# Two layers of gated FFN and three mixers: RWKV, gated delta, attention

A Trainium2 kernel in Tile, and a series of changes to it. Each change is traced through the code, then its result is given.

The kernel keeps the 256 × 1024 activation in SBUF as two 128-partition slices of one tile and runs two layers, each an `ffn`, a `mixers` and a second `ffn`. `unit` holds weight blocks in `raw` tiles 1040 columns wide and splits them on ScalarE and VectorE into `hi` and `lo` parts; `mm3` and `proj_f` sum three partial products per block in PSUM. `mixers` normalises the activation, steps through the generators `rwkv`, `gdn` and `att`, collects their outputs in the four tiles of `self.yo`, and lets `down` multiply these with the output weights and add the result to `self.x`. The tiles of `s4` and `sm` come from the pool `mp` under tags named after size classes, such as `c16` or `c1040`, so tiles of one class share slots. The semaphores are derived from the recorded tile accesses, and a tile's first write waits until its tag has a free slot.

## The inputs

The reference program's inputs, by name, type and shape:

~~~text
x: float32 [1, 256, 1024]
ffn_norm: float32 [2, 2, 1024]
ffn_w_gate: float32 [2, 2, 1024, 2816]
ffn_w_up: float32 [2, 2, 1024, 2816]
ffn_w_down: float32 [2, 2, 2816, 1024]
mix_norm: float32 [2, 1024]
w_in: float32 [2, 1024, 3280]
w_out: float32 [2, 1024, 1024]
att_q_norm: float32 [2, 64]
att_k_norm: float32 [2, 64]
rwkv_mu: float32 [2, 896]
rwkv_w0: float32 [2, 256]
rwkv_w_up: float32 [2, 32, 256]
rwkv_a0: float32 [2, 256]
rwkv_a_up: float32 [2, 32, 256]
rwkv_g_up: float32 [2, 64, 256]
rwkv_k_k: float32 [2, 256]
rwkv_k_a: float32 [2, 256]
rwkv_r_k: float32 [2, 4, 64]
rwkv_gn_w: float32 [2, 256]
rwkv_gn_b: float32 [2, 256]
rwkv_v0: float32 [1, 256]
rwkv_v_down: float32 [1, 256, 32]
rwkv_v_up: float32 [1, 32, 256]
gdn_conv: float32 [2, 4, 768]
gdn_a_log: float32 [2, 4]
gdn_dt_bias: float32 [2, 4]
gdn_o_norm: float32 [2, 64]
~~~

## The kernel

This version passes the check below. Parts that the changes do not touch are left out, as marked.

~~~python
import math
from contextlib import ExitStack
import numpy as np
import concourse.bass as bass
import concourse.tile as tile
from concourse import mybir
F32 = mybir.dt.float32
F32R = mybir.dt.float32r
AF = mybir.ActivationFunctionType
OP = mybir.AluOpType
AX = mybir.AxisListType
L = 256
D = 1024
FF = 2816
UNIT = 1040
SKEW = 3
BR = 3
BH = 5
TMM = "tp"
BMM = 8
BTP = 8
ORDER = ""
NS4 = 18
NS1 = 10
NS2 = 11
S4 = 1040
NEG = -1.0e30
SEL = -3.0e38
_C = {}
_n = 0
for _name, _w in (("ident", 128), ("si", 32), ("m1t", 32), ("m2", 32), ("m4", 32), ("m8", 32), ("m16", 32),
# ... lines 32 to 35 left out
NC_CONST = _n
_P = {}
_n = 0
for _name, _w in (("mu", 7), ("w0", 2), ("a0", 2), ("kk", 2), ("ka", 2), ("rk", 2), ("v0", 2), ("conv", 24),
                  ("qn", 64), ("qns", 64), ("kn", 64), ("kns", 64), ("gnw", 256), ("gnb", 256), ("on", 64),
                  ("dtb", 4), ("alog", 4), ("lup", 256), ("vdn", 64), ("vup", 256)):
    _P[_name] = (_n, _w)
    _n += _w
NC_PAR = _n
def make_consts():
    c = np.zeros((128, NC_CONST), np.float32)
    def put(name, a):
        o, w = _C[name]
        c[:, o:o + w] = np.asarray(a, np.float32).reshape(128, w)
# ... lines 50 to 70 left out
    put("cos", cos.reshape(2, 128, 64).transpose(1, 0, 2))
    put("sin", sin.reshape(2, 128, 64).transpose(1, 0, 2))
    put("hsel", (i[:, None] // 64) == np.arange(2)[None, :])
    put("pwr", np.broadcast_to([-0.5] * 4 + [0.5] * 4, (128, 8)))
    return c
def _cls(n):
    for c in (16, 32, 65, 130, 260, 520, 1040):
        if n <= c:
            return c
class K:
    def __init__(self, ctx, tc, I, out):
        self.tc, self.nc, self.I, self.out = tc, tc.nc, I, out
        nc = tc.nc
        self.V, self.A, self.G, self.T = nc.vector, nc.scalar, nc.gpsimd, nc.tensor
        pool = lambda n: ctx.enter_context(tc.tile_pool(name=n))
        self.cp = pool("cp")
        self.xp = pool("xp")
        self.wp = pool("wp")
        self.mp = pool("mp")
        self.ps = ctx.enter_context(tc.tile_pool(name="ps", space=bass.MemoryType.PSUM))
        per = self.cp.tile([128, 2 * D + NC_CONST + 2 * L + 128], F32, name="per")
        self.x = [per[:, t * D:(t + 1) * D] for t in range(2)]
        o = 2 * D + NC_CONST
        self.cn = per[:, 2 * D:o]
        self.vfirst = per[:, o:o + 2 * L].rearrange("p (b t) -> p b t", b=2)
        self.zero = per[:, o + 2 * L:]
        nc.scalar.dma_start(self.cn, I["consts"])
        self.pp = {}
        for t in range(2):
            nc.sync.dma_start(self.x[t], I["x"][t * 128:(t + 1) * 128, :])
        self.ident = self.c("ident")
    def c(self, name):
        o, w = _C[name]
        return self.cn[:, o:o + w]
    def p(self, l, name):
        o, w = _P[name]
        return self.pp[l][:, o:o + w]
    def mm(self, name="mm"):
        return self.ps.tile([128, 512], F32, tag=name, name=name)
    def tp(self, name="tp"):
        return self.ps.tile([128, 512], F32, tag=name, name=name)
    def s4(self, shape, name, dt=F32):
        n = math.prod(shape)
        assert n <= S4
        t = self.mp.tile([128, _cls(n)], dt, tag=f"c{_cls(n)}", name=name)[:, :n]
        if len(shape) == 1:
            return t
        names = "abcd"[:len(shape)]
        return t.rearrange(f"p ({' '.join(names)}) -> p {' '.join(names)}", **dict(zip(names, shape)))
    def sm(self, shape, name, bufs=2):
        n = math.prod(shape)
        t = self.mp.tile([128, _cls(n)], F32, tag=f"c{_cls(n)}", name=name)[:, :n]
        if len(shape) == 1:
            return t
        names = "abcd"[:len(shape)]
        return t.rearrange(f"p ({' '.join(names)}) -> p {' '.join(names)}", **dict(zip(names, shape)))
    def unit(self, parts, nk, cols):
        raw = self.wp.tile([128, UNIT], F32, tag="raw", name="raw", bufs=BR)
        rv = raw[:, :nk * cols].rearrange("p (k c) -> p k c", k=nk)
        o = 0
        for ap in parts:
# ... lines 132 to 134 left out
        hi = self.wp.tile([128, UNIT], F32R, tag="hi", name="hi", bufs=BH)
        lo = self.wp.tile([128, UNIT], F32R, tag="lo", name="lo", bufs=BH)
        n = nk * cols
        self.A.copy(hi[:, :n], raw[:, :n])
        self.V.tensor_tensor(lo[:, :n], raw[:, :n], hi[:, :n].bitcast(F32), op=OP.subtract)
        return (hi[:, :n].rearrange("p (k c) -> p k c", k=nk), lo[:, :n].rearrange("p (k c) -> p k c", k=nk))
    def units(self, parts, K, per):
        cols = sum(p.shape[1] for p in parts)
        res = []
        for k0 in range(0, K, per):
            k1 = min(K, k0 + per)
            h, l = self.unit([p[k0 * 128:k1 * 128, :] for p in parts], k1 - k0, cols)
            for k in range(k0, k1):
                res.append((h[:, k - k0, :], l[:, k - k0, :]))
        return res
    def mm3(self, ps, x, w, first, last):
        T = self.T
        T.matmul(ps, lhsT=x[0], rhs=w[0], start=first, stop=False)
        T.matmul(ps, lhsT=x[0], rhs=w[1], start=False, stop=False)
        T.matmul(ps, lhsT=x[1], rhs=w[0], start=False, stop=last)
    def split(self, hi, lo, src):
        self.A.copy(hi, src)
        self.V.tensor_tensor(lo, src, hi.bitcast(F32), op=OP.subtract)
    def norm_prep(self, g):
        gb = self.s4([D], "gb")
        self.nc.sync.dma_start(gb, bass.AP(tensor=g.tensor, offset=g.offset, ap=[[0, 128], [1, D]]))
        xh = self.xp.tile([128, 8, L], F32R, name="xh", tag="xh")
        xl = self.xp.tile([128, 8, L], F32R, name="xl", tag="xl")
        return gb, xh, xl
    def norm(self, t, prep):
        gb, xh, xl = prep
        V, A, G, T = self.V, self.A, self.G, self.T
        xt = self.x[t]
        xn = self.s4([D], "xn")
        ss = self.xp.tile([128, 2], F32, name="ss", tag="ss")
        A.activation(xn, xt, AF.Square, accum_out=ss[:, 0:1])
        V.tensor_scalar(ss[:, 0:1], ss[:, 0:1], 1.0 / D, 1e-6, op0=OP.mult, op1=OP.add)
        G.tensor_tensor(ss[:, 1:2], ss[:, 0:1], self.c("pwr")[:, 0:1], op=OP.pow)
        for n in range(2):
            sl = slice(n * 512, (n + 1) * 512)
            V.scalar_tensor_tensor(xn[:, sl], xt[:, sl], ss[:, 1:2], gb[:, sl], op0=OP.mult, op1=OP.mult)
            tp = self.tp()
            for k in range(4):
                T.transpose(tp[:, k * 128:(k + 1) * 128], xn[:, n * 512 + k * 128:n * 512 + (k + 1) * 128], self.ident)
            self.split(xh[:, n * 4:n * 4 + 4, t * 128:(t + 1) * 128], xl[:, n * 4:n * 4 + 4, t * 128:(t + 1) * 128],
                       tp.rearrange("p (k c) -> p k c", k=4))
    def down(self, lhs, w_ap, KC, scale):
        acc = [[self.mm() for n in range(2)] for t in range(2)]
        us = []
        def go(k, t):
            h, l = us[k]
            for n in range(2):
                sl = slice(n * 512, (n + 1) * 512)
                self.mm3(acc[t][n], lhs(k, t), (h[:, sl], l[:, sl]), k == 0, k == KC - 1)
        for k in range(KC):
            us += self.units([w_ap[k * 128:(k + 1) * 128, :]], 1, 1)
            if k < KC - SKEW:
                for t in range(2):
                    go(k, t)
        for t in range(2):
            for k in range(KC - SKEW, KC):
                go(k, t)
            for n in range(2):
                sl = slice(n * 512, (n + 1) * 512)
                self.V.scalar_tensor_tensor(self.x[t][:, sl], acc[t][n], scale, self.x[t][:, sl], op0=OP.mult, op1=OP.add)
    def ffn(self, l, f):
        I, V, A, T = self.I, self.V, self.A, self.T
# ... lines 202 to 204 left out
        _, xh, xl = prep
        wg, wu, wd = I["ffn_w_gate"][l, f], I["ffn_w_up"][l, f], I["ffn_w_down"][l, f]
        hh, hl = [], []
        for c0 in range(0, FF, 512):
            cw = min(512, FF - c0)
            nb = cw // 128
            per = 1024 // cw
            ug = self.units([wg[:, c0:c0 + cw]], 8, per)
            uu = self.units([wu[:, c0:c0 + cw]], 8, per)
            ht = self.s4([4, L], "hth", F32R)
            lt = self.s4([4, L], "htl", F32R)
            hh.append(ht)
            hl.append(lt)
            for t in range(2):
                ts = slice(t * 128, (t + 1) * 128)
                pg, pu = self.mm()[:, :cw], self.mm()[:, :cw]
                for ps, u in ((pg, ug), (pu, uu)):
                    for k in range(8):
                        self.mm3(ps, (xh[:, k, ts], xl[:, k, ts]), u[k], k == 0, k == 7)
                sg = self.sm([512], "sg")[:, :cw]
                A.activation(sg, pg, AF.Silu)
                V.tensor_tensor(sg, sg, pu, op=OP.mult)
                tp = self.tp()
                for b in range(nb):
                    T.transpose(tp[:, b * 128:(b + 1) * 128], sg[:, b * 128:(b + 1) * 128], self.ident)
                self.split(ht[:, :nb, ts], lt[:, :nb, ts], tp[:, :cw].rearrange("p (k c) -> p k c", k=nb))
        def lhs(k, t):
            c, b = divmod(k, 4)
            ts = slice(t * 128, (t + 1) * 128)
            return hh[c][:, b, ts], hl[c][:, b, ts]
        self.down(lhs, wd, FF // 128, 0.5)
    def proj_f(self, w, c0, n, xn, sink):
        _, xh, xl = xn
        T = self.T
        us = self.units([w[:, c0:c0 + n]], 8, 1024 // n)
        ps = self.mm()
        for b in range(n // 128):
            o = ps[:, b * L:(b + 1) * L]
            for k in range(8):
                h, l = us[k][0][:, b * 128:(b + 1) * 128], us[k][1][:, b * 128:(b + 1) * 128]
                T.matmul(o, lhsT=h, rhs=xh[:, k, :], start=k == 0, stop=False)
                T.matmul(o, lhsT=h, rhs=xl[:, k, :], start=False, stop=False)
                T.matmul(o, lhsT=l, rhs=xh[:, k, :], start=False, stop=k == 7)
        sink(ps[:, :n * 2].rearrange("p (b t) -> p b t", t=L))
    def proj_t(self, parts, xn, sink):
        _, xh, xl = xn
        cols = sum(p.shape[1] for p in parts)
        us = self.units(parts, 8, UNIT // cols)
        for t in range(2):
            ts = slice(t * 128, (t + 1) * 128)
            ps = self.mm()[:, :cols]
            for k in range(8):
                self.mm3(ps, (xh[:, k, ts], xl[:, k, ts]), us[k], k == 0, k == 7)
            sink(t, ps)
    def inverse(self, lt, res):
        V, A, G, T = self.V, self.A, self.G, self.T
        bdt = self.sm([4, 128], "bdt")
        G.memset(bdt, 0.0)
        bc = lambda m, w: self.c(m)[:, None, :].to_broadcast([128, 4, w])
        S, ST = self.sm([4, 32], "S"), self.sm([4, 32], "ST")
        flat = lambda ap: ap.rearrange("p h c -> p (h c)")
        blk = [slice(q * 32, (q + 1) * 32) for q in range(4)]
        for r in blk:
            V.tensor_tensor(ST[r], lt[r, :, r], self.c("m1t")[r, None, :].to_broadcast([32, 4, 32]), op=OP.mult)
        V.tensor_tensor(ST, ST, bc("si", 32), op=OP.add)
        V.transpose(flat(S), flat(ST))
        yield
        for b in (2, 4, 8, 16):
            ps = self.tp()[:, :128].rearrange("p (h c) -> p h c", h=4)
# ... lines 274 to 276 left out
            X = self.sm([4, 32], "X")
            V.tensor_tensor(X, ps, bc(f"m{b}", 32), op=OP.mult)
            yield
            ps = self.tp()[:, :128].rearrange("p (h c) -> p h c", h=4)
            for h in range(4):
# ... lines 282 to 285 left out
            S = S2
# ... lines 287 to 291 left out
        X = self.sm([4, 32], "X")
# ... lines 293 to 315 left out
        X = self.sm([4, 64], "X64")
# ... lines 317 to 326 left out
    def solve(self, inv, R, name):
        ps = self.tp()[:, :256].rearrange("p (h c) -> p h c", h=4)
        for h in range(4):
            self.T.matmul(ps[:, h, :], lhsT=inv[:, h, :], rhs=R[:, h, :], start=True, stop=True)
        W = self.sm([4, 64], name + "W")
        self.A.copy(W, ps)
        return W
    def y_out(self, t, y, k0, n):
        tp = self.tp()
        for b in range(n):
            self.T.transpose(tp[:, b * 128:(b + 1) * 128], y[:, b * 128:(b + 1) * 128], self.ident)
        h, l = self.yo[k0 // 4]
        ts = slice(t * 128, (t + 1) * 128)
        k = k0 % 4
        self.split(h[:, k:k + n, ts], l[:, k:k + n, ts], tp[:, :n * 128].rearrange("p (k c) -> p k c", k=n))
    def rwkv(self, l, w, xn):
        V, A, G, T = self.V, self.A, self.G, self.T
        P = lambda n: self.p(l, n)
# ... lines 345 to 366 left out
        V.tensor_scalar(lt[64:128], lt[64:128], 0.5, 0.5, op0=OP.mult, op1=OP.add)
        def lora(lhs, rhs, out, bias):
            ps = self.tp()
            for b in range(2):
                T.matmul(ps[:, b * L:(b + 1) * L], lhsT=lhs(b), rhs=rhs, start=True, stop=True)
            for b in range(2):
                A.activation(out[:, b, :], ps[:, b * L:(b + 1) * L], AF.Tanh, bias=hp[:, bias + b:bias + b + 1], scale=0.5)
# ... lines 374 to 466 left out
        V.scalar_tensor_tensor(kbt[:, 0].rearrange("p (h c) -> p h c", h=4), tp[:, 0:256].rearrange("p (h c) -> p h c", h=4),
                               -1.0, rb[:, 0:4][:, :, None].to_broadcast([128, 4, 64]), op0=OP.mult, op1=OP.mult)
        A.copy(kbt[:, 1], tp[:, 256:512])
        zb = None
        for t in range(2):
            ts = slice(t * 128, (t + 1) * 128)
            vv = vtt[:, t]
            def out(i, terms):
                ps = self.tp()
                for b in range(2):
                    if t:
                        T.matmul(ps[:, b * 128:(b + 1) * 128], lhsT=ar[:, b, t, i, :], rhs=zb[:, b, :], start=True, stop=False,
                                 skip_group_check=True)
                    for h in (2 * b, 2 * b + 1):
                        c = slice(h * 64, (h + 1) * 64)
                        for n, (m, x) in enumerate(terms):
                            T.matmul(ps[:, c], lhsT=m[:, h, i * 128:(i + 1) * 128], rhs=x[:, c], start=not t and n == 0,
                                     stop=n + 1 == len(terms), skip_group_check=True)
                return ps
            ps = out(0, [(mk[t], vv)])
            R = self.sm([4, 64], "rR")
            A.copy(R.rearrange("p h c -> p (h c)"), ps[:, 0:256])
            W = self.solve(inv[t], R, "r")
            Wf = W.rearrange("p h c -> p (h c)")
# ... lines 491 to 502 left out
                zb = zn
            y = self.sm([4, 64], "ry")
            st = self.sm([4, 6], "rst")
            mv = self.sm([4, 2], "rmv")
            for h in range(4):
                V.bn_stats(st[:, h, :], ps[:, h * 64:(h + 1) * 64])
                V.bn_aggr(mv[:, h, :], st[:, h, :])
            V.tensor_scalar(mv[:, :, 1:2], mv[:, :, 1:2], 64e-5, None, op0=OP.add)
            G.tensor_tensor(mv[:, :, 1], mv[:, :, 1], self.c("pwr")[:, 0:4], op=OP.pow)
            for h in range(4):
                V.tensor_scalar(y[:, h, :], ps[:, h * 64:(h + 1) * 64], mv[:, h, 0:1], mv[:, h, 1:2],
                                op0=OP.subtract, op1=OP.mult)
            yf = y.rearrange("p h c -> p (h c)")
            V.tensor_tensor(yf, yf, P("gnw"), op=OP.mult)
            V.tensor_tensor(yf, yf, P("gnb"), op=OP.add)
            for h in range(4):
                V.scalar_tensor_tensor(y[:, h, :], vv[:, h * 64:(h + 1) * 64], rb[:, 8 + t * 4 + h:9 + t * 4 + h], y[:, h, :],
                                       op0=OP.mult, op1=OP.add)
            ps = self.tp()
            T.matmul(ps[:, 0:256], lhsT=lt[64:128, ts], rhs=lup[64:128, :], start=True, stop=True)
            V.tensor_tensor(yf, yf, ps[:, 0:256], op=OP.mult)
            self.y_out(t, yf, 4, 2)
            yield
    def gdn(self, l, w, xn):
        V, A, G, T = self.V, self.A, self.G, self.T
        P = lambda n: self.p(l, n)
# ... lines 529 to 532 left out
        for q, dst in ((0, qk), (1, vv)):
            n = 4 - 2 * q
            G.memset(pg[q][:, :, 0:3], 0.0)
            for j in range(0, n, 2):
                self.proj_f(w, 2248 + (q * 4 + j) * 128, 256, xn, lambda ps: A.copy(pg[q][:, j:j + 2, 3:], ps))
            for j in range(n):
                s = lambda i: cw[:, (q * 4 + j) * 4 + i:(q * 4 + j) * 4 + i + 1]
                A.activation(dst[:, j, :], pg[q][:, j, 3:], AF.Copy, scale=s(3))
                for i in range(3):
                    V.scalar_tensor_tensor(dst[:, j, :], pg[q][:, j, i:i + L], s(i), dst[:, j, :], op0=OP.mult, op1=OP.add)
            for j in range(0, n, 2):
                th = self.sm([2, L], "th")
                A.activation(th, dst[:, j:j + 2], AF.Tanh)
                V.scalar_tensor_tensor(dst[:, j:j + 2], th, 1.0, dst[:, j:j + 2], op0=OP.add, op1=OP.mult)
            yield
        zo = self.sm([2, 4, 64], "zo", 1)
        ba = self.sm([2, 8], "ba", 1)
        zt = self.sm([4, 64], "zt")
        def sink(t, ps):
            zf = zo[:, t].rearrange("p h c -> p (h c)")
            tf = zt.rearrange("p h c -> p (h c)")
            A.activation(zf, ps[:, 0:256], AF.Copy, scale=0.5)
            A.activation(tf, ps[:, 0:256], AF.Tanh, scale=0.5)
            V.tensor_copy(ba[:, t, :], ps[:, 256:264])
            V.scalar_tensor_tensor(zf, tf, 1.0, zf, op0=OP.add, op1=OP.mult)
            V.tensor_tensor(zo[:, t], zo[:, t], P("on")[:, None, :].to_broadcast([128, 4, 64]), op=OP.mult)
        self.proj_t([w[:, 3016:3280]], xn, sink)
        yield
        sp = self.sm([8, 8], "sp", 1)
        be, xx, ab, u, s1, s2, pl, gg = [sp[:, i].rearrange("p (t h) -> p t h", t=2) for i in range(8)]
        bc = lambda ap: ap[:, None, :].to_broadcast([128, 2, 4])
        A.activation(be, ba[:, :, 0:4], AF.Tanh, scale=0.5)
        V.tensor_scalar(be, be, 0.5, 0.5, op0=OP.mult, op1=OP.add)
        V.tensor_tensor(xx, ba[:, :, 4:8], bc(P("dtb")), op=OP.add)
        A.activation(ab, xx, AF.Abs)
        A.activation(u, ab, AF.Exp, scale=-1.0)
        V.tensor_scalar(s1, u, 2.0, None, op0=OP.add)
        V.reciprocal(s1, s1)
        V.tensor_tensor(s1, s1, u, op=OP.mult)
        V.tensor_tensor(s2, s1, s1, op=OP.mult)
        V.tensor_scalar(pl, s2, 1.0 / 17, None, op0=OP.mult)
        for n in (15, 13, 11, 9, 7, 5, 3):
            V.scalar_tensor_tensor(pl, pl, 1.0 / n, s2, op0=OP.add, op1=OP.mult)
        V.scalar_tensor_tensor(pl, pl, 1.0, s1, op0=OP.add, op1=OP.mult)
        V.tensor_scalar(pl, pl, 2.0, None, op0=OP.mult)
        V.scalar_tensor_tensor(gg, xx, 0.0, pl, op0=OP.max, op1=OP.add)
        ea = self.sm([4], "ea")
        A.activation(ea, P("alog"), AF.Exp)
        V.scalar_tensor_tensor(gg, gg, -1.0, bc(ea), op0=OP.mult, op1=OP.mult)
        sq = self.s4([4, L], "gsq")
        A.activation(sq, qk, AF.Square)
        ps = self.tp()
        for t in range(2):
            for j in range(4):
                T.matmul(ps[:, t * 8 + j * 2:t * 8 + j * 2 + 2], lhsT=sq[:, j, t * 128:(t + 1) * 128], rhs=self.c("hsel"),
                         start=True, stop=True)
            T.matmul(ps[:, 16 + t * 4:20 + t * 4], lhsT=self.c("incl"), rhs=gg[:, t, :], start=True, stop=True)
            T.matmul(ps[:, 24 + t * 4:28 + t * 4], lhsT=self.c("gt"), rhs=gg[:, t, :], start=True, stop=True)
        nr = self.sm([4, 2, 8], "nr", 1)
        sse, pw, rc, eg = nr[:, 0], nr[:, 1], nr[:, 2], nr[:, 3]
        V.tensor_scalar(sse.rearrange("p t h -> p (t h)"), ps[:, 0:16], 1e-6, None, op0=OP.add)
        G.tensor_tensor(pw, sse, self.c("pwr")[:, None, :].to_broadcast([128, 2, 8]), op=OP.pow)
        V.reciprocal(rc[:, :, 4:8], sse[:, :, 4:8])
        A.activation(eg.rearrange("p t h -> p (t h)"), ps[:, 16:32], AF.Exp)
# ... lines 597 to 605 left out
        for t in range(2):
            ts = slice(t * 128, (t + 1) * 128)
            dd = [None, self.sm([4, 128], f"dd{t}")]
            dd[0] = self.sm([4, 128], f"de{t}")
            G.tensor_tensor(dd[0], self.c("incl")[:, None, :].to_broadcast([128, 4, 128]),
                            gg[:, t, :][:, :, None].to_broadcast([128, 4, 128]), op=OP.mult)
            ps = self.tp()
            T.matmul(ps, lhsT=self.c("gt"), rhs=dd[0].rearrange("p h c -> p (h c)"), start=True, stop=True)
            A.activation(dd[1].rearrange("p h c -> p (h c)"), ps, AF.Exp)
            G.tensor_tensor(dd[1], dd[1], self.c("incl")[:, None, :].to_broadcast([128, 4, 128]), op=OP.mult)
            tp = self.tp()
            for b in range(2):
                T.transpose(tp[:, b * 128:(b + 1) * 128], vv[:, b, ts], self.ident)
            V.tensor_tensor(vt[:, t], tp[:, 0:256].rearrange("p (h c) -> p h c", h=4),
                            pw[:, t, 4:8][:, :, None].to_broadcast([128, 4, 64]), op=OP.mult)
            m = self.s4([4, 2, 128], f"mg{t}")
            pp = [self.tp(), self.tp()]
# ... lines 623 to 625 left out
                    T.matmul(pp[i][:, b * 256:(b + 1) * 256], lhsT=qk[pr, 2 + b, ts], rhs=qk[pr, b:4:2, ts], start=True, stop=True)
            for h in range(4):
                b, i = divmod(h, 2)
                V.scalar_tensor_tensor(m[:, h], pp[i][:, b * 256:(b + 1) * 256].rearrange("p (q c) -> p q c", q=2),
                                       cs[:, t, h:h + 1], dd[1][:, h, :][:, None, :].to_broadcast([128, 2, 128]),
                                       op0=OP.mult, op1=OP.mult)
            mg.append(m)
            yield
            yield from self.inverse(m[:, :, 1, :], inv)
        tp = self.tp()
        for b in range(2):
            T.transpose(tp[:, b * 128:(b + 1) * 128], qk[:, 2 + b, 0:128], self.ident)
        kt = self.sm([4, 64], "gkt", 1)
        V.tensor_tensor(kt, tp[:, 0:256].rearrange("p (h c) -> p h c", h=4),
                        kc[:, :, None].to_broadcast([128, 4, 64]), op=OP.mult)
        kf = kt.rearrange("p h c -> p (h c)")
        zb = None
        for t in range(2):
            ts = slice(t * 128, (t + 1) * 128)
            R = vt[:, t]
            if t:
# ... lines 647 to 651 left out
                R = self.sm([4, 64], "gR", 1)
# ... lines 653 to 656 left out
                V.tensor_tensor(qz, ps[:, 256:512].rearrange("p (h c) -> p h c", h=4),
                                eG[:, 0, 1, :][:, :, None].to_broadcast([128, 4, 64]), op=OP.mult)
            W = self.solve(inv[t], R, "g")
            Wf = W.rearrange("p h c -> p (h c)")
            if t == 0:
# ... lines 662 to 666 left out
                V.tensor_tensor(zb, ps[:, 0:256].rearrange("p (b c) -> p b c", b=2),
                                self.c("hm")[:, None, :].to_broadcast([128, 2, 128]), op=OP.mult)
            ps = self.tp()[:, 0:256].rearrange("p (h c) -> p h c", h=4)
            for h in range(4):
# ... lines 671 to 674 left out
            else:
                A.copy(u, ps)
            s2 = self.sm([4, 64], "gs2")
            A.activation(s2, u, AF.Square)
# ... lines 679 to 685 left out
            V.tensor_tensor(ss[:, 0], ss[:, 0], ss[:, 1], op=OP.mult)
            V.tensor_tensor(u, u, ss[:, 0][:, :, None].to_broadcast([128, 4, 64]), op=OP.mult)
            V.tensor_tensor(u, u, zo[:, t], op=OP.mult)
            self.y_out(t, u.rearrange("p h c -> p (h c)"), 6, 2)
            yield
    def att(self, l, w, xn):
        V, A, G, T = self.V, self.A, self.G, self.T
        P = lambda n: self.p(l, n)
        rt = self.sm([4, 2, 64], "rt", 1)
        cos = self.c("cos").rearrange("p (t c) -> p t c", t=2)
        sin = self.c("sin").rearrange("p (t c) -> p t c", t=2)
        for i, (a, b) in enumerate((("cos", "qn"), ("sin", "qns"), ("cos", "kn"), ("sin", "kns"))):
            G.tensor_tensor(rt[:, i], self.c(a).rearrange("p (t c) -> p t c", t=2),
                            P(b)[:, None, :].to_broadcast([128, 2, 64]), op=OP.mult)
        def rope(dst, src, c, s, n, tmp):
            bc = lambda ap, w: ap[:, None, :].to_broadcast([128, n, w]) if len(src.shape) == 3 else \
                ap[:, None, None, :].to_broadcast([128, src.shape[1], src.shape[2], w])
            i = (slice(None),) * (len(src.shape) - 1)
            lo, hi = i + (slice(0, 32),), i + (slice(32, 64),)
            V.tensor_tensor(tmp[lo], src[hi], bc(s[:, 0:32], 32), op=OP.mult)
            V.tensor_tensor(tmp[hi], src[lo], bc(s[:, 32:64], 32), op=OP.mult)
            V.tensor_tensor(dst, src, bc(c, 64), op=OP.mult)
            V.tensor_tensor(dst, dst, tmp, op=OP.add)
        kv = [self.sm([328], f"kv{t}") for t in range(2)]
        kT = self.sm([2, L], "kT", 1)
        wi = self.sm([2, 8], "wi", 1)
        def sink_kv(t, ps):
            A.copy(kv[t], ps)
            kk = kv[t][:, 0:128].rearrange("p (g c) -> p g c", g=2)
            tm = self.sm([2, 64], "ktm")
            ss = self.sm([2, 2], "kss")
            A.activation(tm, kk, AF.Square)
            V.tensor_reduce(ss[:, 0], tm, axis=AX.X, op=OP.add)
            V.tensor_scalar(ss[:, 0], ss[:, 0], 1.0 / 64, 1e-6, op0=OP.mult, op1=OP.add)
            G.tensor_tensor(ss[:, 1], ss[:, 0], self.c("pwr")[:, 0:2], op=OP.pow)
            kr = self.sm([4, 64], "kr")
            rope(kr[:, 0:2], kk, rt[:, 2, t], rt[:, 3, t], 2, tm)
            V.tensor_tensor(kr[:, 0:2], kr[:, 0:2], ss[:, 1][:, :, None].to_broadcast([128, 2, 64]), op=OP.mult)
            ki = kv[t][:, 256:320][:, None, :]
            tm2 = self.sm([2, 64], "ktm")
            rope(kr[:, 2:3], ki, cos[:, t], sin[:, t], 1, tm2[:, 0:1])
            V.tensor_copy(kr[:, 3:4], kr[:, 2:3])
            tp = self.tp()
            for i in range(2):
                T.transpose(tp[:, i * 128:(i + 1) * 128], kr[:, 2 * i:2 * i + 2].rearrange("p g c -> p (g c)"), self.ident)
            A.copy(kT[:, :, t * 128:(t + 1) * 128], tp[:, 0:256].rearrange("p (i c) -> p i c", i=2))
            V.tensor_scalar(wi[:, t], kv[t][:, 320:328], 8 ** -0.5 * 64 ** -0.5, None, op0=OP.mult)
        self.proj_t([w[:, 512:768], w[:, 1280:1352]], xn, sink_kv)
        yield
        qiT = [None, None]
        def sink_qi(t, ps):
            q, tm, qr = self.sm([8, 64], "q"), self.sm([8, 64], "tm"), self.sm([8, 64], "qr")
            A.copy(q, ps.rearrange("p (h c) -> p h c", h=8))
            rope(qr, q, cos[:, t], sin[:, t], 8, tm)
            tp = self.tp()
            for j in range(4):
                T.transpose(tp[:, j * 128:(j + 1) * 128], qr[:, 2 * j:2 * j + 2].rearrange("p h c -> p (h c)"), self.ident)
            qiT[t] = self.sm([4, 128], f"qiT{t}")
            A.copy(qiT[t], tp.rearrange("p (j c) -> p j c", j=4))
        self.proj_t([w[:, 768:1280]], xn, sink_qi)
        yield
        sb = []
        for t in range(2):
            nk = 128 * (t + 1)
            cb = self.c("cb")[:, 256 - nk:256]
            wk = self.sm([2, 256], f"wk{t}", 1)
            acc, bias = wk[:, 0, 0:nk], wk[:, 1, 0:nk]
            for jj in range(2):
                pp = [self.tp(), self.tp()]
# ... lines 755 to 759 left out
                for i in range(2):
                    rl = self.sm([2, 256], "rl")
                    A.activation(rl[:, :, 0:nk], pp[i].rearrange("p (j c) -> p j c", j=2)[:, :, 0:nk], AF.Relu)
                    for j in range(2):
                        h = 4 * jj + 2 * j + i
                        V.scalar_tensor_tensor(acc, rl[:, j, 0:nk], wi[:, t, h:h + 1], cb if h == 0 else acc,
                                               op0=OP.mult, op1=OP.add)
            m8 = self.sm([8], "m8")
            for i in range(8):
                V.max(m8, acc)
                V.match_replace(acc, m8, acc, SEL)
            V.tensor_scalar(bias, acc, -2.0e38, NEG, op0=OP.is_gt, op1=OP.mult)
            V.tensor_tensor(bias, bias, cb, op=OP.add)
            sb.append(bias)
            yield
        qT = [None, None]
        def sink_q(t, ps):
            q, tm, qr = self.sm([8, 64], "q"), self.sm([8, 64], "tm"), self.sm([8, 64], "qr")
            A.copy(q, ps.rearrange("p (h c) -> p h c", h=8))
            ss = self.sm([2, 8], "qss")
            A.activation(tm, q, AF.Square)
# ... lines 781 to 795 left out
        for t in range(2):
# ... lines 797 to 802 left out
            for rr in range(2):
# ... lines 804 to 809 left out
                for r in range(2):
                    for g in range(2):
                        i = 4 * rr + 2 * r + g
                        V.tensor_tensor_reduce(out=s[i // hs][:, i % hs, :], in0=pp[g][:, r * 256:r * 256 + nk], in1=sb[t],
                                               scale=1.0, scalar=-3.0e38, op0=OP.add, op1=OP.max, accum_out=mx[:, i:i + 1])
            V.tensor_scalar(nm, mx, -0.125, None, op0=OP.mult)
            for i in range(8):
                se = s[i // hs][:, i % hs, :]
                A.activation(se, se, AF.Exp, bias=nm[:, i:i + 1], scale=0.125, accum_out=sm[:, i:i + 1])
            V.reciprocal(ri, sm)
            yield
            po = self.tp("po")
            for q in range(2):
                for c in range(t + 1):
                    tp = self.tp()
                    for i in range(4):
                        T.transpose(tp[:, i * 128:(i + 1) * 128], s[(q * 4 + i) // hs][:, (q * 4 + i) % hs, c * 128:(c + 1) * 128], self.ident)
                    A.copy(pT[q * 4 // hs][:, (q * 4) % hs:(q * 4) % hs + 4, c, :], tp.rearrange("p (i c) -> p i c", i=4))
                for i in range(4):
                    h = q * 4 + i
                    g = h % 2
                    for c in range(t + 1):
                        T.matmul(po[:, h * 64:(h + 1) * 64], lhsT=pT[h // hs][:, h % hs, c, :], rhs=kv[c][:, 128 + g * 64:192 + g * 64],
                                 start=c == 0, stop=c == t)
            o = self.sm([8, 64], f"o{t}")
            V.tensor_tensor(o.rearrange("p (g r) c -> p r g c", g=2), po.rearrange("p (r g c) -> p r g c", r=4, g=2),
                            ri.rearrange("p (r g) -> p r g", g=2)[:, :, :, None].to_broadcast([128, 4, 2, 64]), op=OP.mult)
            self.y_out(t, o.rearrange("p h c -> p (h c)"), 0, 4)
            yield
    def mixers(self, l):
        I = self.I
        self.pp[l] = self.cp.tile([128, NC_PAR], F32, name="pp", tag="pp")
        self.nc.sync.dma_start(self.pp[l], I["params"][l])
        xn = self.norm_prep(I["mix_norm"][l])
        for t in range(2):
            self.norm(t, xn)
        w = I["w_in"][l]
        self.yo = [(self.s4([4, L], f"yh{i}", F32R), self.s4([4, L], f"yl{i}", F32R)) for i in range(2)]
        gens = {"r": self.rwkv(l, w, xn), "g": self.gdn(l, w, xn), "a": self.att(l, w, xn)}
        for c in ORDER:
            next(gens[c], None)
        for g in gens.values():
            for _ in g:
                pass
        def lhs(k, t):
            h, lo = self.yo[k // 4]
            ts = slice(t * 128, (t + 1) * 128)
            return h[:, k % 4, ts], lo[:, k % 4, ts]
        self.down(lhs, I["w_out"][l], 8, 1.0)
    def setup_mix(self):
        self.G.memset(self.zero, 0.0)
_BIG = ["ffn_norm", "ffn_w_gate", "ffn_w_up", "ffn_w_down", "mix_norm", "w_in", "w_out"]
def build(tc, I, out):
    with ExitStack() as ctx:
        k = K(ctx, tc, I, out)
        k.setup_mix()
        for l in range(2):
            k.ffn(l, 0)
            k.mixers(l)
            k.ffn(l, 1)
        for t in range(2):
            k.nc.sync.dma_start(out[t * 128:(t + 1) * 128, :], k.x[t])
def pack(inp):
    p = np.zeros((2, 128, NC_PAR), np.float32)
    def put(l, name, a, rows=slice(0, 128)):
        o, w = _P[name]
        p[l, rows, o:o + w] = a
    for l in range(2):
# ... lines 878 to 891 left out
        put(l, "gnb", inp["rwkv_gn_b"][l][None])
        put(l, "on", inp["gdn_o_norm"][l][None])
        put(l, "dtb", inp["gdn_dt_bias"][l][None])
        put(l, "alog", inp["gdn_a_log"][l][None])
# ... lines 896 to 903 left out
def kernel(**inputs):
# ... lines 905 to 912 left out
    aps = {k: nc.dram_tensor(f"in_{k}", v.shape, mybir.dt.from_np(v.dtype), kind="ExternalInput").ap() for k, v in arrays.items()}
    out = nc.dram_tensor("out", (L, D), F32, kind="ExternalOutput").ap()
# ... lines 915 to 919 left out
~~~

## The check

Each version is built for the chip and then run in the instruction-level simulator with its race detector on. The run must end, and the outputs must be finite and agree with the reference within bounds. A version can fail by a data race (a PSUM bank conflict among them), a semaphore race, a deadlock, NaN or inf, wrong values, a read of memory that it has not written, or a refusal by the build. The simulator fills memory that was never written with NaN and refuses most reads of bytes that still belong to an earlier tile. Tile gives a tile its slot at its first write; tiles of one tag take their slots in the order in which the code first writes them, while other ready work may be reordered; a deadlock over slots is found when the kernel is built.

## Change 1, to the kernel above

~~~diff
--- before.py
+++ after.py
@@ -708,9 +708,11 @@
             V.tensor_tensor(dst, dst, tmp, op=OP.add)
         kv = [self.sm([328], f"kv{t}") for t in range(2)]
         kT = self.sm([2, L], "kT", 1)
+        self.ba = self.sm([2, 8], "ba", 1)
         wi = self.sm([2, 8], "wi", 1)
         def sink_kv(t, ps):
-            A.copy(kv[t], ps)
+            A.copy(kv[t], ps[:, 0:328])
+            A.copy(self.ba[:, t, :], ps[:, 328:336])
             kk = kv[t][:, 0:128].rearrange("p (g c) -> p g c", g=2)
             tm = self.sm([2, 64], "ktm")
             ss = self.sm([2, 2], "kss")
@@ -730,7 +732,7 @@
                 T.transpose(tp[:, i * 128:(i + 1) * 128], kr[:, 2 * i:2 * i + 2].rearrange("p g c -> p (g c)"), self.ident)
             A.copy(kT[:, :, t * 128:(t + 1) * 128], tp[:, 0:256].rearrange("p (i c) -> p i c", i=2))
             V.tensor_scalar(wi[:, t], kv[t][:, 320:328], 8 ** -0.5 * 64 ** -0.5, None, op0=OP.mult)
-        self.proj_t([w[:, 512:768], w[:, 1280:1352]], xn, sink_kv)
+        self.proj_t([w[:, 512:768], w[:, 1280:1352], w[:, 3272:3280]], xn, sink_kv)
         yield
         qiT = [None, None]
         def sink_qi(t, ps):
~~~

The change gives `att` a `self.ba` tile, appends the weight columns 3272 to 3280 to the `proj_t` call that feeds `sink_kv`, and copies the two column ranges of `ps` out separately. Two things are to be checked: whether the three 336-column blocks that `units` now packs fit in `UNIT`, and whether `self.ba` can take and free a `c16` slot without blocking later tiles of that tag.

`proj_t` adds the widths: 256 + 72 + 8 = 336 columns. It passes `UNIT // cols` = 1040 // 336 = 3, so `units` cuts the eight blocks into 3, 3 and 2, and the largest group takes 3 × 336 = 1008 of 1040 columns. `ps` has 336 fp32 columns, within the 512 that the Trainium skill (PSUM — Partial Sum Buffer) gives one bank. The ranges `0:328` and `328:336` match `kv[t]` and `self.ba[:, t, :]`. The blocks fit.

`self.ba`, `wi` and `kss` hold 16, 16 and 4 elements, all class `c16`. With `ORDER` empty, `rwkv` and `gdn` are exhausted before `att` begins, and `gdn` uses its own local `ba`. At t = 0, `self.ba` and then `kss` are written: two live. The last reader of `kss` precedes the write of `wi`: two again. At t = 1, `A.copy(self.ba[:, t, :], ps[:, 328:336])` ends the use of `self.ba` before the second `kss` is written beside `wi`: two. The kernel above already needs two there, so the peak is unchanged.

Verdict: it passes the check.

Result: the version passed the check.

## Change 2, on top of change 1

This one passes the check and is taken as given; later changes start from it.

~~~diff
--- before.py
+++ after.py
@@ -14,12 +14,17 @@
 FF = 2816
 UNIT = 1040
 SKEW = 3
+WO = "67450123"
+N4 = 0
+N2 = 0
+N1 = 0
+N05 = 0
 BR = 3
 BH = 5
 TMM = "tp"
 BMM = 8
 BTP = 8
-ORDER = ""
+ORDER = "grgrraagrrarrrrggagrgggrrggrgrrrgrgargrgrggagggaaggrgrgrgrgarrrggrgrgggrrgr"
 NS4 = 18
 NS1 = 10
 NS2 = 11
@@ -77,6 +82,8 @@
     for c in (16, 32, 65, 130, 260, 520, 1040):
         if n <= c:
             return c
+def _bufs(n):
+    return {1040: N4, 520: N2, 260: N1, 130: N05}.get(_cls(n)) or None
 class K:
     def __init__(self, ctx, tc, I, out):
         self.tc, self.nc, self.I, self.out = tc, tc.nc, I, out
@@ -178,16 +185,17 @@
                 T.transpose(tp[:, k * 128:(k + 1) * 128], xn[:, n * 512 + k * 128:n * 512 + (k + 1) * 128], self.ident)
             self.split(xh[:, n * 4:n * 4 + 4, t * 128:(t + 1) * 128], xl[:, n * 4:n * 4 + 4, t * 128:(t + 1) * 128],
                        tp.rearrange("p (k c) -> p k c", k=4))
-    def down(self, lhs, w_ap, KC, scale):
+    def down(self, lhs, w_ap, order, scale):
+        KC = len(order)
         acc = [[self.mm() for n in range(2)] for t in range(2)]
         us = []
         def go(k, t):
             h, l = us[k]
             for n in range(2):
                 sl = slice(n * 512, (n + 1) * 512)
-                self.mm3(acc[t][n], lhs(k, t), (h[:, sl], l[:, sl]), k == 0, k == KC - 1)
+                self.mm3(acc[t][n], lhs(order[k], t), (h[:, sl], l[:, sl]), k == 0, k == KC - 1)
         for k in range(KC):
-            us += self.units([w_ap[k * 128:(k + 1) * 128, :]], 1, 1)
+            us += self.units([w_ap[order[k] * 128:(order[k] + 1) * 128, :]], 1, 1)
             if k < KC - SKEW:
                 for t in range(2):
                     go(k, t)
@@ -232,7 +240,7 @@
             c, b = divmod(k, 4)
             ts = slice(t * 128, (t + 1) * 128)
             return hh[c][:, b, ts], hl[c][:, b, ts]
-        self.down(lhs, wd, FF // 128, 0.5)
+        self.down(lhs, wd, range(FF // 128), 0.5)
     def proj_f(self, w, c0, n, xn, sink):
         _, xh, xl = xn
         T = self.T
@@ -509,9 +517,9 @@
                 V.bn_aggr(mv[:, h, :], st[:, h, :])
             V.tensor_scalar(mv[:, :, 1:2], mv[:, :, 1:2], 64e-5, None, op0=OP.add)
             G.tensor_tensor(mv[:, :, 1], mv[:, :, 1], self.c("pwr")[:, 0:4], op=OP.pow)
+            V.scalar_tensor_tensor(mv[:, :, 0], mv[:, :, 0], -1.0, mv[:, :, 1], op0=OP.mult, op1=OP.mult)
             for h in range(4):
-                V.tensor_scalar(y[:, h, :], ps[:, h * 64:(h + 1) * 64], mv[:, h, 0:1], mv[:, h, 1:2],
-                                op0=OP.subtract, op1=OP.mult)
+                A.activation(y[:, h, :], ps[:, h * 64:(h + 1) * 64], AF.Identity, bias=mv[:, h, 0:1], scale=mv[:, h, 1:2])
             yf = y.rearrange("p h c -> p (h c)")
             V.tensor_tensor(yf, yf, P("gnw"), op=OP.mult)
             V.tensor_tensor(yf, yf, P("gnb"), op=OP.add)
@@ -545,19 +553,10 @@
                 A.activation(th, dst[:, j:j + 2], AF.Tanh)
                 V.scalar_tensor_tensor(dst[:, j:j + 2], th, 1.0, dst[:, j:j + 2], op0=OP.add, op1=OP.mult)
             yield
-        zo = self.sm([2, 4, 64], "zo", 1)
-        ba = self.sm([2, 8], "ba", 1)
-        zt = self.sm([4, 64], "zt")
-        def sink(t, ps):
-            zf = zo[:, t].rearrange("p h c -> p (h c)")
-            tf = zt.rearrange("p h c -> p (h c)")
-            A.activation(zf, ps[:, 0:256], AF.Copy, scale=0.5)
-            A.activation(tf, ps[:, 0:256], AF.Tanh, scale=0.5)
-            V.tensor_copy(ba[:, t, :], ps[:, 256:264])
-            V.scalar_tensor_tensor(zf, tf, 1.0, zf, op0=OP.add, op1=OP.mult)
-            V.tensor_tensor(zo[:, t], zo[:, t], P("on")[:, None, :].to_broadcast([128, 4, 64]), op=OP.mult)
-        self.proj_t([w[:, 3016:3280]], xn, sink)
-        yield
+        while self.ba is None:
+            yield
+        ba = self.ba
+        zo = self.sm([2, 4, 64], "zo")
         sp = self.sm([8, 8], "sp", 1)
         be, xx, ab, u, s1, s2, pl, gg = [sp[:, i].rearrange("p (t h) -> p t h", t=2) for i in range(8)]
         bc = lambda ap: ap[:, None, :].to_broadcast([128, 2, 4])
@@ -579,6 +578,7 @@
         ea = self.sm([4], "ea")
         A.activation(ea, P("alog"), AF.Exp)
         V.scalar_tensor_tensor(gg, gg, -1.0, bc(ea), op0=OP.mult, op1=OP.mult)
+        yield
         sq = self.s4([4, L], "gsq")
         A.activation(sq, qk, AF.Square)
         ps = self.tp()
@@ -632,6 +632,15 @@
             mg.append(m)
             yield
             yield from self.inverse(m[:, :, 1, :], inv)
+        def sink(t, ps):
+            zf = zo[:, t].rearrange("p h c -> p (h c)")
+            zt = self.sm([256], "zt")
+            A.activation(zf, ps, AF.Copy, scale=0.5)
+            A.activation(zt, ps, AF.Tanh, scale=0.5)
+            V.scalar_tensor_tensor(zf, zt, 1.0, zf, op0=OP.add, op1=OP.mult)
+            G.tensor_tensor(zo[:, t], zo[:, t], P("on")[:, None, :].to_broadcast([128, 4, 64]), op=OP.mult)
+        self.proj_t([w[:, 3016:3272]], xn, sink)
+        yield
         tp = self.tp()
         for b in range(2):
             T.transpose(tp[:, b * 128:(b + 1) * 128], qk[:, 2 + b, 0:128], self.ident)
@@ -702,8 +711,8 @@
                 ap[:, None, None, :].to_broadcast([128, src.shape[1], src.shape[2], w])
             i = (slice(None),) * (len(src.shape) - 1)
             lo, hi = i + (slice(0, 32),), i + (slice(32, 64),)
-            V.tensor_tensor(tmp[lo], src[hi], bc(s[:, 0:32], 32), op=OP.mult)
-            V.tensor_tensor(tmp[hi], src[lo], bc(s[:, 32:64], 32), op=OP.mult)
+            G.tensor_tensor(tmp[lo], src[hi], bc(s[:, 0:32], 32), op=OP.mult)
+            G.tensor_tensor(tmp[hi], src[lo], bc(s[:, 32:64], 32), op=OP.mult)
             V.tensor_tensor(dst, src, bc(c, 64), op=OP.mult)
             V.tensor_tensor(dst, dst, tmp, op=OP.add)
         kv = [self.sm([328], f"kv{t}") for t in range(2)]
@@ -847,17 +856,16 @@
             self.norm(t, xn)
         w = I["w_in"][l]
         self.yo = [(self.s4([4, L], f"yh{i}", F32R), self.s4([4, L], f"yl{i}", F32R)) for i in range(2)]
+        self.ba = None
         gens = {"r": self.rwkv(l, w, xn), "g": self.gdn(l, w, xn), "a": self.att(l, w, xn)}
-        for c in ORDER:
-            next(gens[c], None)
-        for g in gens.values():
-            for _ in g:
-                pass
+        self.steps = {"r": 0, "g": 0, "a": 0}
+        for c in ORDER + "a" * 99 + "r" * 99 + "g" * 99:
+            self.steps[c] += next(gens[c], 0) is None
         def lhs(k, t):
             h, lo = self.yo[k // 4]
             ts = slice(t * 128, (t + 1) * 128)
             return h[:, k % 4, ts], lo[:, k % 4, ts]
-        self.down(lhs, I["w_out"][l], 8, 1.0)
+        self.down(lhs, I["w_out"][l], [int(c) for c in WO], 1.0)
     def setup_mix(self):
         self.G.memset(self.zero, 0.0)
 _BIG = ["ffn_norm", "ffn_w_gate", "ffn_w_up", "ffn_w_down", "mix_norm", "w_in", "w_out"]
~~~

## Change 3, on top of change 2

~~~diff
--- before.py
+++ after.py
@@ -119,14 +119,14 @@
     def s4(self, shape, name, dt=F32):
         n = math.prod(shape)
         assert n <= S4
-        t = self.mp.tile([128, _cls(n)], dt, tag=f"c{_cls(n)}", name=name)[:, :n]
+        t = self.mp.tile([128, _cls(n)], dt, tag=f"c{_cls(n)}", name=name, bufs=_bufs(n))[:, :n]
         if len(shape) == 1:
             return t
         names = "abcd"[:len(shape)]
         return t.rearrange(f"p ({' '.join(names)}) -> p {' '.join(names)}", **dict(zip(names, shape)))
     def sm(self, shape, name, bufs=2):
         n = math.prod(shape)
-        t = self.mp.tile([128, _cls(n)], F32, tag=f"c{_cls(n)}", name=name)[:, :n]
+        t = self.mp.tile([128, _cls(n)], F32, tag=f"c{_cls(n)}", name=name, bufs=_bufs(n))[:, :n]
         if len(shape) == 1:
             return t
         names = "abcd"[:len(shape)]
@@ -717,11 +717,9 @@
             V.tensor_tensor(dst, dst, tmp, op=OP.add)
         kv = [self.sm([328], f"kv{t}") for t in range(2)]
         kT = self.sm([2, L], "kT", 1)
-        self.ba = self.sm([2, 8], "ba", 1)
         wi = self.sm([2, 8], "wi", 1)
         def sink_kv(t, ps):
-            A.copy(kv[t], ps[:, 0:328])
-            A.copy(self.ba[:, t, :], ps[:, 328:336])
+            A.copy(kv[t], ps)
             kk = kv[t][:, 0:128].rearrange("p (g c) -> p g c", g=2)
             tm = self.sm([2, 64], "ktm")
             ss = self.sm([2, 2], "kss")
@@ -741,7 +739,7 @@
                 T.transpose(tp[:, i * 128:(i + 1) * 128], kr[:, 2 * i:2 * i + 2].rearrange("p g c -> p (g c)"), self.ident)
             A.copy(kT[:, :, t * 128:(t + 1) * 128], tp[:, 0:256].rearrange("p (i c) -> p i c", i=2))
             V.tensor_scalar(wi[:, t], kv[t][:, 320:328], 8 ** -0.5 * 64 ** -0.5, None, op0=OP.mult)
-        self.proj_t([w[:, 512:768], w[:, 1280:1352], w[:, 3272:3280]], xn, sink_kv)
+        self.proj_t([w[:, 512:768], w[:, 1280:1352]], xn, sink_kv)
         yield
         qiT = [None, None]
         def sink_qi(t, ps):
~~~

The change passes `bufs=_bufs(n)` to the `mp` tiles and takes the `self.ba` tile, its copy and its eight weight columns out of `att`. Two things are to be checked: whether `_bufs` leaves each `mp` tag enough slots for its live tiles, and whether `self.ba` is assigned so that `gdn` leaves its `while` loop and writes its blocks of `self.yo` before `down` reads them.

`N4`, `N2`, `N1` and `N05` are 0, so for 1040, 520, 260 and 130 `_bufs` evaluates `0 or None`; for 16, 32 and 65 the lookup itself gives `None`. `s4` and `sm` pass `None` for every class and set no slot count.

`mixers` sets `self.ba = None` before it creates the generators. The diff deletes `self.ba = self.sm([2, 8], "ba", 1)`, the line of `att` that replaced that value. Once past its `q` loop, `gdn` therefore yields inside `while self.ba is None:` at every resumption. The driver walks the finite string `ORDER + "a" * 99 + "r" * 99 + "g" * 99` and ends with `gdn` still suspended there.

So `gdn` never reaches its `y_out` with `6, 2`, which fills blocks 2 and 3 of `self.yo[1]`. `rwkv` fills only blocks 0 and 1, by `self.y_out(t, yf, 4, 2)`, and that write gives `yh1` its slot. `WO` starts with 6, so the first matmul in `down` takes `lhs(6, 0)`, block 2 of `yh1`: bytes that `yh1` never wrote, holding what an earlier `c1040` tile left.

Verdict: it reads memory that it has not written, or goes out of bounds.

Result: the version read memory that it had not written, or went out of bounds.

~~~text
RuntimeError: Attempt to read data for sbuf tensor yh1_1567 (id: 246) accessed memory that's potentially conflicting with
  - pb0_1725 (line 122, 
~~~

## Change 4, on top of change 2

~~~diff
--- before.py
+++ after.py
@@ -119,14 +119,14 @@
     def s4(self, shape, name, dt=F32):
         n = math.prod(shape)
         assert n <= S4
-        t = self.mp.tile([128, _cls(n)], dt, tag=f"c{_cls(n)}", name=name)[:, :n]
+        t = self.mp.tile([128, _cls(n)], dt, tag=f"c{_cls(n)}", name=name, bufs=_bufs(n))[:, :n]
         if len(shape) == 1:
             return t
         names = "abcd"[:len(shape)]
         return t.rearrange(f"p ({' '.join(names)}) -> p {' '.join(names)}", **dict(zip(names, shape)))
     def sm(self, shape, name, bufs=2):
         n = math.prod(shape)
-        t = self.mp.tile([128, _cls(n)], F32, tag=f"c{_cls(n)}", name=name)[:, :n]
+        t = self.mp.tile([128, _cls(n)], F32, tag=f"c{_cls(n)}", name=name, bufs=_bufs(n))[:, :n]
         if len(shape) == 1:
             return t
         names = "abcd"[:len(shape)]
@@ -632,15 +632,6 @@
             mg.append(m)
             yield
             yield from self.inverse(m[:, :, 1, :], inv)
-        def sink(t, ps):
-            zf = zo[:, t].rearrange("p h c -> p (h c)")
-            zt = self.sm([256], "zt")
-            A.activation(zf, ps, AF.Copy, scale=0.5)
-            A.activation(zt, ps, AF.Tanh, scale=0.5)
-            V.scalar_tensor_tensor(zf, zt, 1.0, zf, op0=OP.add, op1=OP.mult)
-            G.tensor_tensor(zo[:, t], zo[:, t], P("on")[:, None, :].to_broadcast([128, 4, 64]), op=OP.mult)
-        self.proj_t([w[:, 3016:3272]], xn, sink)
-        yield
         tp = self.tp()
         for b in range(2):
             T.transpose(tp[:, b * 128:(b + 1) * 128], qk[:, 2 + b, 0:128], self.ident)
@@ -711,8 +702,8 @@
                 ap[:, None, None, :].to_broadcast([128, src.shape[1], src.shape[2], w])
             i = (slice(None),) * (len(src.shape) - 1)
             lo, hi = i + (slice(0, 32),), i + (slice(32, 64),)
-            G.tensor_tensor(tmp[lo], src[hi], bc(s[:, 0:32], 32), op=OP.mult)
-            G.tensor_tensor(tmp[hi], src[lo], bc(s[:, 32:64], 32), op=OP.mult)
+            V.tensor_tensor(tmp[lo], src[hi], bc(s[:, 0:32], 32), op=OP.mult)
+            V.tensor_tensor(tmp[hi], src[lo], bc(s[:, 32:64], 32), op=OP.mult)
             V.tensor_tensor(dst, src, bc(c, 64), op=OP.mult)
             V.tensor_tensor(dst, dst, tmp, op=OP.add)
         kv = [self.sm([328], f"kv{t}") for t in range(2)]
~~~

The change passes `bufs=_bufs(n)` to the `mp` tiles, removes the late `sink` and its `proj_t` call from `gdn`, and moves two `rope` multiplies from GpSimd to VectorE. Two things are to be checked: whether `zo[:, t]` is written before `gdn` multiplies `u` by it, and whether both halves of `tmp` in `rope` are written before the add into `dst`.

`zo = self.sm([2, 4, 64], "zo")` names a tile and writes nothing. In the version it starts from, `proj_t` calls `sink` for t = 0 and 1, and `sink` fills `zo[:, t]` by `A.activation(zf, ps, AF.Copy, scale=0.5)`, a `V.scalar_tensor_tensor` and a `G.tensor_tensor`. The diff deletes all of these with the `proj_t` call. The reader `V.tensor_tensor(u, u, zo[:, t], op=OP.mult)` stays, and `gdn` gets there, because the first step of `att` sets `self.ba` and so ends the `while` loop. At t = 0 this multiply reads 256 columns that have no producer to wait for.

In `rope`, `lo` is `0:32` and `hi` is `32:64`, so the two moved multiplies cover all 64 columns of `tmp` before `V.tensor_tensor(dst, dst, tmp, op=OP.add)`. The Trainium skill (VectorE: DVE Perf Modes) says the drain alone does not make such a same-engine read safe; the recorded dependency on `tmp` supplies the semaphore. That place holds.

The gate `zo` is read unwritten, and on a chip arbitrary bytes would scale the output.

Verdict: it reads memory that it has not written, or goes out of bounds.

Result: the version read memory that it had not written, or went out of bounds.

~~~text
RuntimeError: Attempt to read data for sbuf tensor zo_2359 (id: 357) accessed memory that's uninitialized
~~~
